# First down-projection pass rewritten with 64-row PE tiles into two PSUM bank pairs, with evacuation moved to VectorE

A Trainium2 kernel in raw Bass, reviewed for correctness before it was run.

## The reference

~~~python
import math
import jax
import jax.numpy as jnp
from jax import lax
import numpy as np
D_MODEL = 2048
BATCH = 1
SEQ = 256
DEPTH = 1
HEAD_DIM = 64
SCALE = HEAD_DIM ** -0.5
Q_BLOCK = 128
NORM_EPS = 1e-6
NEG = -1e30
TINY = 1e-30
DIL_GROUPS = ((128, 1), (512, 4), (2048, 16))
N_DIL_GROUPS = 3
A_HEADS = 8
A_WIDTH = A_HEADS * HEAD_DIM
B_HEADS = 16
B_KV_GROUPS = 2
B_HEADS_PER_GROUP = B_HEADS // B_KV_GROUPS
CMP_LEN = 32
CMP_STRIDE = 16
CMP_HIDDEN = 256
SEL_LEN = 64
SEL_TOPK = 16
SEL_LOCAL = 2
FORCED_SCORE = 1e6
WIN = 512
B_WIDTH = B_HEADS * HEAD_DIM
C_HEADS = 8
C_VDIM = 2 * HEAD_DIM
C_WIDTH = C_HEADS * C_VDIM
N_BUCKETS = 32
BIAS_MAX_DIST = 2048
N_BIAS_A = N_DIL_GROUPS * A_HEADS
N_BIAS_HEADS = N_BIAS_A + B_HEADS + C_HEADS
D_FF = 4 * D_MODEL
N_BRANCHES = 3
IN_SPLITS = (
    3 * N_DIL_GROUPS * A_HEADS * HEAD_DIM,
    B_HEADS * HEAD_DIM,
    6 * B_KV_GROUPS * HEAD_DIM,
    3 * B_HEADS,
    C_HEADS * 2 * HEAD_DIM,
    C_HEADS * 2 * HEAD_DIM,
    C_HEADS * C_VDIM,
    N_BRANCHES * D_MODEL,
)
IN_COLS = sum(IN_SPLITS)
IN_OFFSETS = tuple(int(v) for v in np.cumsum(IN_SPLITS)[:-1])
kernel_name = "hybrid_gated_dilated_nsa_diff_block"
def rms_norm(x, gain):
    xf = x.astype(jnp.float32)
    y = xf * lax.rsqrt(jnp.mean(xf * xf, axis=-1, keepdims=True) + NORM_EPS)
    return (y * gain.astype(jnp.float32)).astype(x.dtype)
def masked_softmax(logits, mask):
    logits = jnp.where(mask, logits, NEG)
    m = jnp.max(logits, axis=-1, keepdims=True)
    e = jnp.where(mask, jnp.exp(logits - m), 0.0)
    s = jnp.maximum(jnp.sum(e, axis=-1, keepdims=True), TINY)
    return e / s, (m + jnp.log(s))[..., 0]
def t5_bucket(dist):
    exact = N_BUCKETS // 2
    d = jnp.maximum(dist, 0)
    logd = jnp.log(jnp.maximum(d, 1).astype(jnp.float32) / exact)
    far = exact + (logd / math.log(BIAS_MAX_DIST / exact) * (N_BUCKETS - exact)).astype(jnp.int32)
    return jnp.where(d < exact, d, jnp.minimum(far, N_BUCKETS - 1))
def sweep_query_blocks(block_fn, seq):
    out = lax.map(block_fn, jnp.arange(seq // Q_BLOCK))
    out = jnp.moveaxis(out, 0, 1)
    return out.reshape((out.shape[0], seq) + out.shape[3:])
def dilated_attention(q, k, v, rel_a):
    seq = q.shape[1]
    def block(bi):
        t = bi * Q_BLOCK + jnp.arange(Q_BLOCK)
        qb = lax.dynamic_slice_in_dim(q, bi * Q_BLOCK, Q_BLOCK, axis=1)
        outs, lses = [], []
        for g, (win, dil) in enumerate(DIL_GROUPS):
            offs = jnp.arange(win // dil + 1) * dil
            idx = t[:, None] - offs[None, :]
            valid = idx >= 0
            idx = jnp.maximum(idx, 0)
            kg = k[:, :, g][:, idx]
            vg = v[:, :, g][:, idx]
            logits = jnp.einsum("bqhd,bqjhd->bhqj", qb[:, :, g], kg).astype(jnp.float32) * SCALE
            bias = rel_a[t5_bucket(offs), g].T.astype(jnp.float32)
            p, lse = masked_softmax(logits + bias[None, :, None, :], valid[None, None])
            outs.append(jnp.einsum("bhqj,bqjhd->bqhd", p.astype(v.dtype), vg))
            lses.append(jnp.transpose(lse, (0, 2, 1)))
        wts = jax.nn.softmax(jnp.stack(lses, axis=0), axis=0).astype(v.dtype)
        return (wts[0][..., None] * outs[0] + wts[1][..., None] * outs[1]
                + wts[2][..., None] * outs[2])
    return sweep_query_blocks(block, seq)
def nsa_attention(q, kv, gates, cmp_k_pos, cmp_v_pos, cmp_k_w1, cmp_k_w2, cmp_v_w1, cmp_v_w2, rel_b):
    bsz, seq = q.shape[:2]
    G, Hg, hd = B_KV_GROUPS, B_HEADS_PER_GROUP, HEAD_DIM
    qg = q.reshape(bsz, seq, G, Hg, hd)
    k_cmp, v_cmp, k_sel, v_sel, k_win, v_win = [kv[:, :, i] for i in range(6)]
    t_all = jnp.arange(seq)
    n_cmp = (seq - CMP_LEN) // CMP_STRIDE + 1
    starts = jnp.arange(n_cmp) * CMP_STRIDE
    cidx = starts[:, None] + jnp.arange(CMP_LEN)[None, :]
    def compress(kx, pos, w1, w2):
        blocks = kx[:, cidx] + pos[None, None, :, None, :]
        blocks = jnp.transpose(blocks, (0, 1, 3, 2, 4)).reshape(bsz, n_cmp, G, CMP_LEN * hd)
        return jax.nn.gelu(blocks @ w1) @ w2
    kc = compress(k_cmp, cmp_k_pos, cmp_k_w1, cmp_k_w2)
    vc = compress(v_cmp, cmp_v_pos, cmp_v_w1, cmp_v_w2)
    cmask = (starts + CMP_LEN - 1)[None, :] <= t_all[:, None]
    logits_c = jnp.einsum("bsghd,bngd->bghsn", qg, kc).astype(jnp.float32) * SCALE
    p_cmp, _ = masked_softmax(logits_c, cmask)
    o_cmp = jnp.einsum("bghsn,bngd->bsghd", p_cmp.astype(v_cmp.dtype), vc)
    n_sel = seq // SEL_LEN
    top = min(SEL_TOPK, n_sel)
    bstart = jnp.arange(n_sel) * SEL_LEN
    overlap = ((starts[:, None] < bstart[None, :] + SEL_LEN)
               & (starts[:, None] + CMP_LEN > bstart[None, :])).astype(jnp.float32)
    score = jnp.einsum("bghsn,nj->bgsj", p_cmp, overlap)
    cur = t_all // SEL_LEN
    back = cur[:, None] - jnp.arange(n_sel)[None, :]
    forced = (jnp.arange(n_sel)[None, :] == 0) | ((back >= 0) & (back < SEL_LOCAL))
    score = jnp.where(forced, FORCED_SCORE, score)
    score = jnp.where(bstart[None, :] <= t_all[:, None], score, NEG)
    _, sel_idx = lax.top_k(score, top)
    k_blk = jnp.transpose(k_sel.reshape(bsz, n_sel, SEL_LEN, G, hd), (0, 3, 1, 2, 4))
    v_blk = jnp.transpose(v_sel.reshape(bsz, n_sel, SEL_LEN, G, hd), (0, 3, 1, 2, 4))
    bidx = jnp.arange(bsz)[:, None, None, None]
    gidx = jnp.arange(G)[None, :, None, None]
    rel_bg = jnp.transpose(rel_b, (1, 0, 2))
    def sel_block(bi):
        qs = bi * Q_BLOCK
        t = qs + jnp.arange(Q_BLOCK)
        qb = lax.dynamic_slice_in_dim(qg, qs, Q_BLOCK, axis=1)
        ib = lax.dynamic_slice_in_dim(sel_idx, qs, Q_BLOCK, axis=2)
        kb = k_blk[bidx, gidx, ib].reshape(bsz, G, Q_BLOCK, top * SEL_LEN, hd)
        vb = v_blk[bidx, gidx, ib].reshape(bsz, G, Q_BLOCK, top * SEL_LEN, hd)
        kpos = (ib[..., None] * SEL_LEN + jnp.arange(SEL_LEN)).reshape(bsz, G, Q_BLOCK, top * SEL_LEN)
        dist = t[None, None, :, None] - kpos
        bias = rel_bg[gidx, t5_bucket(dist)]
        logits = (jnp.einsum("bqghd,bgqkd->bghqk", qb, kb).astype(jnp.float32) * SCALE
                  + jnp.transpose(bias, (0, 1, 4, 2, 3)).astype(jnp.float32))
        p, _ = masked_softmax(logits, (dist >= 0)[:, :, None])
        return jnp.einsum("bghqk,bgqkd->bqghd", p.astype(vb.dtype), vb)
    o_sel = sweep_query_blocks(sel_block, seq)
    kw = jnp.pad(k_win, ((0, 0), (WIN, 0), (0, 0), (0, 0)))
    vw = jnp.pad(v_win, ((0, 0), (WIN, 0), (0, 0), (0, 0)))
    def win_block(bi):
        qs = bi * Q_BLOCK
        t = qs + jnp.arange(Q_BLOCK)
        qb = lax.dynamic_slice_in_dim(qg, qs, Q_BLOCK, axis=1)
        kb = lax.dynamic_slice_in_dim(kw, qs, Q_BLOCK + WIN, axis=1)
        vb = lax.dynamic_slice_in_dim(vw, qs, Q_BLOCK + WIN, axis=1)
        kpos = qs - WIN + jnp.arange(Q_BLOCK + WIN)
        dist = t[:, None] - kpos[None, :]
        valid = (dist >= 0) & (dist < WIN) & (kpos[None, :] >= 0)
        bias = jnp.transpose(rel_b[t5_bucket(dist)], (2, 3, 0, 1)).astype(jnp.float32)
        logits = jnp.einsum("bqghd,bkgd->bghqk", qb, kb).astype(jnp.float32) * SCALE + bias
        p, _ = masked_softmax(logits, valid)
        return jnp.einsum("bghqk,bkgd->bqghd", p.astype(vb.dtype), vb)
    o_win = sweep_query_blocks(win_block, seq)
    shp = (bsz, seq, B_HEADS, hd)
    out = (gates[..., 0:1] * o_cmp.reshape(shp) + gates[..., 1:2] * o_sel.reshape(shp)
           + gates[..., 2:3] * o_win.reshape(shp))
    return out.reshape(bsz, seq, B_WIDTH)
def diff_attention(q, k, v, lam_vecs, sub_gain, rel_c, lam_init):
    bsz, seq = q.shape[:2]
    lv = lam_vecs.astype(jnp.float32)
    lam = jnp.exp(jnp.sum(lv[0] * lv[1])) - jnp.exp(jnp.sum(lv[2] * lv[3])) + lam_init
    kpos = jnp.arange(seq)
    def block(bi):
        t = bi * Q_BLOCK + jnp.arange(Q_BLOCK)
        qb = lax.dynamic_slice_in_dim(q, bi * Q_BLOCK, Q_BLOCK, axis=1)
        dist = t[:, None] - kpos[None, :]
        bias = jnp.transpose(rel_c[t5_bucket(dist)], (2, 0, 1)).astype(jnp.float32)
        logits = jnp.einsum("bqhcd,bkhcd->bchqk", qb, k).astype(jnp.float32) * SCALE + bias
        p, _ = masked_softmax(logits, dist >= 0)
        attn = p[:, 0] - lam * p[:, 1]
        return jnp.einsum("bhqk,bkhd->bqhd", attn.astype(v.dtype), v)
    o = sweep_query_blocks(block, seq)
    o = rms_norm(o, sub_gain) * (1.0 - lam_init)
    return o.reshape(bsz, seq, C_WIDTH)
def setup_inputs(seed: int = 0) -> dict:
    key = jax.random.key(seed)
    ks = jax.random.split(key, 24)
    f32 = jnp.float32
    L = DEPTH
    def w(k, shape, fan_in):
        return jax.random.normal(k, shape, f32) * fan_in ** -0.5
    def gain(k, shape):
        return 1.0 + 0.02 * jax.random.normal(k, shape, f32)
    return {
        "x": jax.random.normal(ks[0], (BATCH, SEQ, D_MODEL), f32),
        "rel_bias": 0.2 * jax.random.normal(ks[1], (N_BUCKETS, N_BIAS_HEADS), f32),
        "w_in": w(ks[2], (L, D_MODEL, IN_COLS), D_MODEL),
        "cmp_k_pos": 0.2 * jax.random.normal(ks[3], (L, CMP_LEN, HEAD_DIM), f32),
        "cmp_v_pos": 0.2 * jax.random.normal(ks[4], (L, CMP_LEN, HEAD_DIM), f32),
        "cmp_k_w1": w(ks[5], (L, CMP_LEN * HEAD_DIM, CMP_HIDDEN), CMP_LEN * HEAD_DIM),
        "cmp_k_w2": w(ks[6], (L, CMP_HIDDEN, HEAD_DIM), CMP_HIDDEN),
        "cmp_v_w1": w(ks[7], (L, CMP_LEN * HEAD_DIM, CMP_HIDDEN), CMP_LEN * HEAD_DIM),
        "cmp_v_w2": w(ks[8], (L, CMP_HIDDEN, HEAD_DIM), CMP_HIDDEN),
        "diff_lambda": 0.1 * jax.random.normal(ks[9], (L, 4, HEAD_DIM), f32),
        "diff_norm": gain(ks[10], (L, C_VDIM)),
        "w_branch_a": w(ks[11], (L, A_WIDTH, D_MODEL), A_WIDTH),
        "w_branch_b": w(ks[12], (L, B_WIDTH, D_MODEL), B_WIDTH),
        "w_branch_c": w(ks[13], (L, C_WIDTH, D_MODEL), C_WIDTH),
        "w_out": w(ks[14], (L, D_MODEL, D_MODEL), D_MODEL),
        "norm_mix_pre": gain(ks[15], (L, D_MODEL)),
        "norm_mix_post": gain(ks[16], (L, D_MODEL)),
        "norm_mlp_pre": gain(ks[17], (L, D_MODEL)),
        "norm_mlp_post": gain(ks[18], (L, D_MODEL)),
        "w_up": w(ks[19], (L, D_MODEL, D_FF), D_MODEL),
        "w_down": w(ks[20], (L, D_FF, D_MODEL), D_FF),
    }
def reference(x, rel_bias, w_in, cmp_k_pos, cmp_v_pos, cmp_k_w1, cmp_k_w2, cmp_v_w1, cmp_v_w2,
              diff_lambda, diff_norm, w_branch_a, w_branch_b, w_branch_c, w_out,
              norm_mix_pre, norm_mix_post, norm_mlp_pre, norm_mlp_post, w_up, w_down):
    bsz, seq, _ = x.shape
    rel_a = rel_bias[:, :N_BIAS_A].reshape(N_BUCKETS, N_DIL_GROUPS, A_HEADS)
    rel_b = rel_bias[:, N_BIAS_A:N_BIAS_A + B_HEADS].reshape(N_BUCKETS, B_KV_GROUPS, B_HEADS_PER_GROUP)
    rel_c = rel_bias[:, N_BIAS_A + B_HEADS:]
    for l in range(DEPTH):
        lam_init = 0.8 - 0.6 * math.exp(-0.3 * l)
        h = rms_norm(x, norm_mix_pre[l])
        proj = h @ w_in[l]
        a_qkv, b_q, b_kv, b_gate, c_q, c_k, c_v, m_gate = jnp.split(proj, IN_OFFSETS, axis=-1)
        a = a_qkv.reshape(bsz, seq, 3, N_DIL_GROUPS, A_HEADS, HEAD_DIM)
        o_a = dilated_attention(a[:, :, 0], a[:, :, 1], a[:, :, 2], rel_a).reshape(bsz, seq, A_WIDTH)
        o_b = nsa_attention(b_q.reshape(bsz, seq, B_HEADS, HEAD_DIM),
                            b_kv.reshape(bsz, seq, 6, B_KV_GROUPS, HEAD_DIM),
                            jax.nn.sigmoid(b_gate.reshape(bsz, seq, B_HEADS, 3)),
                            cmp_k_pos[l], cmp_v_pos[l], cmp_k_w1[l], cmp_k_w2[l],
                            cmp_v_w1[l], cmp_v_w2[l], rel_b)
        o_c = diff_attention(c_q.reshape(bsz, seq, C_HEADS, 2, HEAD_DIM),
                             c_k.reshape(bsz, seq, C_HEADS, 2, HEAD_DIM),
                             c_v.reshape(bsz, seq, C_HEADS, C_VDIM),
                             diff_lambda[l], diff_norm[l], rel_c, lam_init)
        g = jax.nn.sigmoid(m_gate.reshape(bsz, seq, N_BRANCHES, D_MODEL))
        mixed = (g[:, :, 0] * (o_a @ w_branch_a[l]) + g[:, :, 1] * (o_b @ w_branch_b[l])
                 + g[:, :, 2] * (o_c @ w_branch_c[l]))
        x = x + rms_norm(mixed @ w_out[l], norm_mix_post[l])
        h = rms_norm(x, norm_mlp_pre[l])
        u = jnp.square(jax.nn.relu(h @ w_up[l]))
        x = x + rms_norm(u @ w_down[l], norm_mlp_post[l])
    return x
_drawn_inputs = setup_inputs
def setup_inputs(seed=0):
    import zlib
    import numpy as np
    out = dict(_drawn_inputs(seed))
    spreads = {}
    factors = {'cmp_k_pos': 78.403,
     'diff_lambda': 3.712,
     'diff_norm': 3.6,
     'norm_mix_post': 10.626,
     'norm_mlp_pre': 36.152,
     'norm_mlp_post': 60.346,
     'cmp_v_pos': 2.842}
    for name, (base, spread) in spreads.items():
        noise = np.random.default_rng([zlib.crc32(name.encode()), seed]).standard_normal(out[name].shape)
        drawn = base * np.exp(spread * noise) if base else spread * noise
        out[name] = jnp.asarray(drawn.astype(out[name].dtype))
    for name, factor in factors.items():
        out[name] = (out[name] * factor).astype(out[name].dtype)
    return out
~~~

## The kernel before

This version passed the check below.

Parts that the change does not touch are left out, as marked.

~~~python
import math
from collections import namedtuple
from contextlib import ExitStack
import concourse.bass as bass
from concourse import mybir
from concourse.alu_op_type import AluOpType as ALU
F32 = mybir.dt.float32
F32R = mybir.dt.float32r
ACT = mybir.ActivationFunctionType
AX = mybir.AxisListType.X
P = 128
D = 2048
SEQ = 256
HD = 64
DFF = 8192
KC = D // P
W = 512
UR = 2
RING = 4
LEAD = 3
EPS = 1e-6
SCALE = HD ** -0.5
TINY = 1e-30
NEG = -1e30
LAM_INIT = 0.8 - 0.6
NCMP = 15
CSTRIDE = 16
A_Q, A_K, A_V = 0, 1536, 3072
B_Q, B_KV = 4608, 5632
C_Q, C_K, C_V = 6448, 7472, 8496
M_G = 9520
B_LAST = 304
CH = KC // UR
ORDER = [("qk_a", 6, CH), ("v_a", 3, CH), ("q_b", 2, CH), ("kv_b", 2, CH), ("qk_c", 4, CH), ("v_c", 2, CH),
         ("gate", 12, CH), ("branch", 4, 10), ("out", 4, CH),
         ("up0", 8, CH), ("down0", 4, 16), ("up1", 8, CH), ("down1", 4, 16)]
U0, C0 = {}, {}
_u = _c0 = 0
for _n, _c, _k in ORDER:
    U0[_n], C0[_n] = _u, _c0
    _u += _c * _k
    _c0 += 3 * _c if _n == "branch" else _c
UNITS = _u
UNITS_BEFORE_BRANCH = U0["branch"]
V_OF = {"gate": 0, "branch": 6, "out": 2, "down1": 2}
S_OF = {"branch": 0, "out": 2, "down1": 2, "gate": 2, "up0": 2, "up1": 2}
T_OF = {"v_a": 0, "v_c": 0, "gate": 0, "out": 0, "down0": 0, "down1": 0}
V0, S0, T0 = {}, {}, {}
_v = _s = _t = 0
for _n, _c, _k in ORDER:
    V0[_n], S0[_n], T0[_n] = _v, _s, _t
    _v += _c * V_OF.get(_n, 1)
    _s += _c * S_OF.get(_n, 1)
    _t += _c * T_OF.get(_n, 1)
STORE_AT = 3
Pair = namedtuple("Pair", "kind s t o q_tile k_tile row row_step out first last")
def attention_pairs():
    pairs = []
    for k in range(4):
        for g in range(3):
            pairs.append(Pair("a", 9 * k + g, 9 * k + 9 + g, 9 * k + 10 + g, 4 * g + k, 4 * g + k, 8 * g + 2 * k, 1,
                              k, g == 0, g == 2))
    for q in range(16):
        h, br = q // 2, q % 2
        pairs.append(Pair("b", 38 + 3 * q, 41 + 3 * q, 44 + 3 * q, h, h // 4 + 2 * br, 24 + 2 * h, 1,
                          4 + h, br == 0, br == 1))
    for h in range(8):
        pairs.append(Pair("c", 89 + 5 * h, 94 + 5 * h, 99 + 5 * h, h, h, 40 + h, 0, 12 + h, True, True))
    return pairs
PAIRS = attention_pairs()
NA, NAB, NPAIR = 12, 28, 36
XS = U0["q_b"]
NSLOT = UNITS_BEFORE_BRANCH - XS
S_SLOT = {pr.s: p for p, pr in enumerate(PAIRS)}
T_SLOT = {pr.t: p for p, pr in enumerate(PAIRS)}
O_SLOT = {pr.o: p for p, pr in enumerate(PAIRS)}
EXP_SLOT = {(pr.s + 2 if pr.kind == "a" else pr.s): p for p, pr in enumerate(PAIRS)}
SCALE_SLOT = {(pr.s + 5 if pr.kind == "a" else pr.s + 1): p for p, pr in enumerate(PAIRS)}
STAGE_T = {12: 6, 21: 7, 30: 8, 34: 9, 42: 10, 49: 11, 57: 12, 66: 13}
STAGE_CHUNK = {6: 0, 7: 1, 10: 4, 11: 5, 12: 6, 13: 7}
BLOCKS_AT = [92, 93, 97, 98, 102, 103, 107, 108]
B0 = 150
C_AT = [2, 3, 4, 5]
C_BANKS = [7, 5]
SPLIT_AT = [2, 2, 3, 4, 5, 6, 16, 16, 17, 17]
SLOT_BANKS = [0, 1, 6]
O_BANK = 7
# ... lines 88 to 93 left out
FIRST = "first"
MID_ORDER = [(0, 0), (0, 1), (1, 0), (1, 1), (0, 2), (1, 2), (0, 3), (1, 3)]
MID_READY = {tb: n + 1 for n, tb in enumerate(MID_ORDER)}
class Pos:
# ... lines 98 to 105 left out
    def loads(self):
# ... lines 107 to 109 left out
        return self.i * (16 * (self.per // RING)) + r
def wait(eng, sem, value):
    if not (isinstance(value, int) and value <= 0):
        eng.wait_ge(sem, value)
def trunk(nc, x, rel_bias, w_in, cmp_k_pos, cmp_v_pos, cmp_k_w1, cmp_k_w2, cmp_v_w1, cmp_v_w2, diff_lambda,
          diff_norm, w_branch_a, w_branch_b, w_branch_c, w_out, norm_mix_pre, norm_mix_post, norm_mlp_pre,
          norm_mlp_post, w_up, w_down, identity, bucket_onehot, distance_mask, block_mask, out):
    bias_table = nc.dram_tensor("bias_table", (48, 512), F32, kind="Internal").ap()
    gate_dram = nc.dram_tensor("gate_dram", (P, 12, 1024), F32, kind="Internal").ap()
# ... lines 119 to 121 left out
    def sem(name):
        if name not in sems:
            sems[name] = ctx.enter_context(nc.semaphore(name))
# ... lines 125 to 227 left out
    ps = ctx.enter_context(nc.psum_tensor("ps", [P, 8, 512], F32))
    T_BANK = 6
# ... lines 230 to 234 left out
    BR_UNITS = [2, 4, 4]
    BR_KC = [0, 4, 12]
    LATE_DST = {6: (q_b, 0), 7: (q_b, 4), 8: (cmp_t, 0), 9: (k_b, 0), 10: (q_c, 0), 11: (k_c, 0), 12: (q_c, 4),
                13: (k_c, 4)}
    QUERIES = {"a": q_a, "b": q_b, "c": q_c}
    KEYS = {"a": k_a, "b": k_b, "c": k_c}
# ... lines 241 to 253 left out
    def _(sp):
# ... lines 255 to 298 left out
        def load_gates(n, b):
            sp.wait_ge(sem("gates_stored"), 16 * (4 * b + n + 1))
            wait(sp, sem("merge_done"), n - 1)
            sp.dma_start(gates_in[:, n % 2, b, :, :].rearrange("p t n -> p (t n)"), gate_dram[:, 4 * b + n, :]
                         ).then_inc(sem(f"gates_loaded{n % 2}_{b}"), 16)
# ... lines 304 to 323 left out
        def up(h, i):
            for c in range(2):
                chunk(Pos(U0[f"up{h}"] + CH * c, 2 * CH, i), w_up_v, 0, CH, i * (2 * W) + (h * DFF // 2 + W * c))
        def down(h, i):
            chunk(Pos(U0[f"down{h}"], 16, i), w_down_v, 32 * h, 16, i * W)
        for h in range(2):
# ... lines 330 to 340 left out
    def _(pool):
# ... lines 342 to 354 left out
        for p, pr in enumerate(PAIRS):
            for d in range(2):
                m = 2 * p + d
                wait(pool, sem("logits_ready"), m - 3)
                pool.dma_start(bias[:, m % 4, :], hankel[pr.row + pr.row_step * d]).then_inc(
                    sem(f"bias_loaded{m % 4}"), 16)
# ... lines 361 to 373 left out
        pool.wait_ge(sem("gates_stored"), 16 * 12)
        pool.dma_start(gain_row[:, :], bass.AP(norm_mix_post.tensor, 0, [[0, P], [1, D]])).then_inc(sem("gain_loaded"), 16)
        pool.wait_ge(sem("merge_done"), 4)
        for t in range(2):
            pool.dma_start(mid[:, t, :], x[0, t * P:(t + 1) * P, :]).then_inc(sem("x_again"), 16)
        pool.wait_ge(sem("evac_v"), V0["up0"])
        pool.dma_start(gain_row[:, :], bass.AP(norm_mlp_post.tensor, 0, [[0, P], [1, D]])).then_inc(sem("gain_loaded"), 16)
    @block.tensor
    def _(pe):
        def unit(u, slot, hi, lo, kc, pair, cols=W, first=False, last=False, free=None):
            pe.wait_ge(sem("lo_ready"), u.count(1))
            for t in range(2):
                if free is not None:
                    for name, value in free[t]:
                        wait(pe, sem(name), value)
                acc = ps[:, 2 * pair + t, 0:cols]
                for k in range(UR):
                    tok = slice(t * P, (t + 1) * P)
                    a, b = first and k == 0, last and k == UR - 1
                    pe.matmul(acc, hi[:, kc + k, tok], w_hi[:, slot, k, 0:cols], start=a, stop=False)
                    pe.matmul(acc, hi[:, kc + k, tok], w_lo[:, slot, k, 0:cols], start=False, stop=False)
                    mm = pe.matmul(acc, lo[:, kc + k, tok], w_hi[:, slot, k, 0:cols], start=False, stop=b)
                if last and t == 0:
                    mm.then_inc(sem("half_done"), 1)
            mm.then_inc(sem("unit_used"), 1)
        def chunk(u, n, hi, lo, kc, pair, cols=W, s0=0, between=(), free=None, before_last=None, ends=True):
            for j in range(n):
                if before_last and j == n - 2:
                    before_last()
                unit(u + j, (s0 + j) % RING, hi, lo, kc + UR * j, pair, cols, j == 0, ends and j == n - 1,
                     free if j == 0 else None)
                if j == 1:
                    for f in between:
                        f()
        def half_pass(u, n, hi, lo, kc, t, first=0, before=None, free=()):
            for name, value in free:
                wait(pe, sem(name), value)
            tok = slice(t * P, (t + 1) * P)
            for j in range(first, n):
                if before and j in before:
                    before[j]()
                pe.wait_ge(sem("lo_ready"), (u + j).count(1))
                slot, c = (u + j).k % RING, kc + UR * j
                for k in range(UR):
                    a, b = j == 0 and k == 0, j == n - 1 and k == UR - 1
                    pe.matmul(ps[:, t, :], hi[:, c + k, tok], w_hi[:, slot, k, :], start=a, stop=False)
                    pe.matmul(ps[:, t, :], hi[:, c + k, tok], w_lo[:, slot, k, :], start=False, stop=False)
                    mm = pe.matmul(ps[:, t, :], lo[:, c + k, tok], w_hi[:, slot, k, :], start=False, stop=b)
                if t == 0 and j == n - 1:
                    mm.then_inc(sem("half_done"), 1)
                if t == 1:
                    mm.then_inc(sem("unit_used"), 1)
        def transposed(t, source, ready):
            for name, value in ready:
                wait(pe, sem(name), value)
            wait(pe, sem("tevac_v"), t.count())
            wait(pe, sem("tevac_s"), t.count())
            for q in range(4):
                for h in range(2):
                    tr = pe.transpose(ps[:, T_BANK + q // 2, 256 * (q % 2) + P * h:256 * (q % 2) + P * h + P],
                                      source(q, h), ident[:, :])
            tr.then_inc(sem("transposed"), 1)
        def first_chunk(k, u, src, ready, free, also=None):
            def pair(g):
                ready(g)
                wait(pe, sem(f"h_lo{k}"), 2 * (g - 3))
                for c in range(2):
                    for t in range(2):
# ... lines 442 to 461 left out
        def bias_table_product():
            pe.wait_ge(sem("const_loaded"), 16 * 6)
            pe.matmul(ps[0:48, 6, :], rel[:, :], onehot[:, :], start=True, stop=True).then_inc(sem("table_mm"), 1)
        def stage_tiles(slot):
            return lambda q, h: stage[:, slot, h, q * P:(q + 1) * P]
        def pair_free(name, n, i=0):
            per = 2 if name.startswith("qk") else 1
            return [[("evac_v", Pos(V0[name] + n, per, i).count())], [("evac_s", Pos(S0[name] + n, per, i).count())]]
        def tiles_out(t, slot, name, n, per=0, i=0):
            e, es = Pos(V0[name] + n, per, i), Pos(S0[name] + n, per, i)
            return lambda: transposed(t, stage_tiles(slot), [("evac_v", e.count()), ("evac_s", es.count())])
        def qk(name, i, between):
            chunk(Pos(U0[name], 2 * CH, i), CH, h_hi, h_lo, 0, 0, between=between, free=pair_free(name, -1, i))
            chunk(Pos(U0[name] + CH, 2 * CH, i), CH, h_hi, h_lo, 0, 1, free=pair_free(name, 0, i),
                  between=[tiles_out(Pos(T0[name], 2, i), 0, name, 1, 2, i)])
        def values(name, i, between=()):
            chunk(Pos(U0[name], CH, i), CH, h_hi, h_lo, 0, 0, between=between, free=pair_free(name, 0, i))
        first_chunk(0, Pos(U0["qk_a"]), x_in, lambda g: pe.wait_ge(sem(f"x_loaded{g // 2}"), 16), None,
# ... lines 480 to 492 left out
        def slot_half(n, t):
            c, s = divmod(n, CH)
            cols = B_LAST if c == 3 else W
            pe.wait_ge(sem("lo_ready"), XS + n + 1)
            if s == 0:
                if c == 0:
                    pe.wait_ge(sem(("evac_v", "evac_s")[t]), (V0, S0)[t]["q_b"])
                elif t:
                    name, value = taken(c - 1, 0)
                    pe.wait_ge(sem(name), value)
                elif c == 1:
                    pe.wait_ge(sem("tevac_v"), 6)
                    pe.wait_ge(sem("tevac_s"), 6)
                else:
                    name, value = taken(c - 2, 1)
                    pe.wait_ge(sem(name), value)
            acc, tok, slot = ps[:, slot_bank(c, t), 0:cols], slice(t * P, (t + 1) * P), n % RING
            for k in range(UR):
# ... lines 511 to 565 left out
        def outputs(p):
# ... lines 567 to 576 left out
            else:
# ... lines 578 to 580 left out
                for s in range(2):
                    for d in range(2):
                        pt = p_t[:, 2 * (p % 2) + d, :]
                        mm = pe.matmul(ps[64 * d:64 * d + 64, bank, P * s:2 * P], value(p, s, d),
                                       pt[:, 0:2 * P] if s == 0 else pt[:, 2 * P:3 * P],
                                       start=pr.first and s == 0, stop=pr.last and s == 1)
            mm.then_inc(sem("pv_done"), 1)
        def compress_first(v):
            if v == 0:
# ... lines 590 to 593 left out
            for c in range(KC):
                strip = slice(32 * (c % 4), 32 * (c % 4) + 32)
                mm = pe.matmul(ps[strip, 2 + v, 0:256], blocks_t[:, v, c, :], (w1k, w1v)[v][:, c, :],
                               start=c < 4, stop=c >= KC - 4)
            mm.then_inc(sem("hidden_rows"), 1)
        def hidden_transposes():
            pe.wait_ge(sem("hidden_copied"), 1)
# ... lines 601 to 605 left out
        def compress2():
# ... lines 607 to 611 left out
            for g in range(2):
                for hc in range(2):
                    mm = pe.matmul(ps[:, 3, 64 + 64 * g:128 + 64 * g],
                                   hid_v[:, hc, g, :, :].rearrange("p a n -> p (a n)"), w2v[:, hc, :],
                                   start=hc == 0, stop=hc == 1)
            mm.then_inc(sem("compressed_mm"), 1)
        def cmp_scores():
            pe.wait_ge(sem("compressed"), 1)
            pe.wait_ge(sem("o_split_lo"), 6)
            for t in range(2):
                for h in range(8):
                    mm = pe.matmul(ps[:, 4 + t, 2 * NCMP * h:2 * NCMP * (h + 1)], q_b[:, h, t * P:(t + 1) * P],
                                   kc_diag[:, h // 4, :, :].rearrange("p a n -> p (a n)"), start=True, stop=True)
            mm.then_inc(sem("cmp_scores"), 1)
        def cmp_transposes():
            pe.wait_ge(sem("cmp_probs"), 1)
# ... lines 628 to 633 left out
        def cmp_outputs():
            pe.wait_ge(sem("cmp_pt_copied"), 1)
            for h in range(8):
                q, e = h // 2, h % 2
                mm = pe.matmul(ps[:, 2 + h // 2, 256 * (h % 2):256 * (h % 2) + 256],
                               vc_diag[:, q // 2, 2 * e:2 * e + 2, :].rearrange("p a n -> p (a n)"),
                               cmp_pt[:, 2 * q:2 * q + 2, :].rearrange("p a n -> p (a n)"), start=True, stop=True)
            mm.then_inc(sem("cmp_pv"), 1)
        def output_transposes(j):
            pe.wait_ge(sem("c_ready"), 1)
            pe.wait_ge(sem("pt_copied1"), NPAIR)
            pe.wait_ge(sem("o_taken"), 20)
            wait(pe, sem("o_split_lo"), j + 1 if j >= 2 else 0)
            for c in range(2):
                for t in range(2):
# ... lines 649 to 669 left out
            if n in S_SLOT:
                scores(S_SLOT[n])
            for f in pe_steps.get(n - B0, ()):
                f()
        pe.wait_ge(sem("o_split_lo"), 10)
        pe.wait_ge(sem("evac_s"), S0["branch"])
        for n in range(4):
            for b in range(3):
                before = sum(BR_UNITS[:b])
                t = Pos(T0["branch"] + n - 1)
                between = [] if (n == 0 or b != 1) else [
                    lambda t=t, n=n: transposed(t, lambda q, h: br_stage[:, (n - 1) % 2, h, q * P:(q + 1) * P],
                                                [("merge_done", n)])]
                chunk(Pos(U0["branch"] + 10 * n + before), BR_UNITS[b], o_hi, o_lo, BR_KC[b], b,
                      s0=(10 * n + before) % RING, between=between,
                      free=[[("evac_v", V0["branch"] + 2 * (3 * n + b - 3) + 1 + h if n else 0)] for h in range(2)])
        def plain(name, i, n, hi, lo, between=(), before_last=None):
            if name.startswith("down") and isinstance(i, int):
                free = [[("evac_s", S0[name] - 3)], [("evac_s", S0[name] - 2)]]
            elif name == "out" and isinstance(i, int):
                free = [[("evac_v", V0[name] - 5)], [("evac_v", V0[name] - 4)]]
            elif name in ("out", "down1"):
                free = [[("evac_v", Pos(V0[name] + h, 2, i).count(-1))] for h in range(2)]
            else:
                free = [[("evac_v", Pos(V0[name], 1, i).count())], [("evac_s", Pos(S0[name], 1, i).count())]]
            chunk(Pos(U0[name], n, i), n, hi, lo, 0, 0, free=free, between=between, before_last=before_last)
        plain("out", 0, CH, h_hi, h_lo, [lambda: transposed(
            Pos(T0["branch"] + 3), lambda q, h: br_stage[:, 1, h, q * P:(q + 1) * P], [("merge_done", 4)])],
            before_last=lambda: pe.wait_ge(sem("tevac_v"), T0["out"]))
        with pe.Fori(1, 3) as i:
            plain("out", i, CH, h_hi, h_lo)
        def mid_pair(n):
            halves, g = ([n // 4], n % 4) if n < 8 else ([0, 1], n - 4)
            for t in halves:
                pe.wait_ge(sem("mid_ready"), MID_READY[t, g // 2])
            wait(pe, sem("h_lo2"), 2 * (n - 3))
            for c in range(2):
                for t in halves:
                    kc = 2 * g + c
                    tr = pe.transpose(ps[:, 2 + g % 4, 256 * c + P * t:256 * c + P * t + P],
                                      mid[:, t, kc * P:(kc + 1) * P], ident[:, :])
            tr.then_inc(sem("h_t2"), 1)
        u3 = Pos(U0["out"] + 3 * CH)
        chunk(u3, 4, h_hi, h_lo, 0, 0, free=[[("evac_v", V0["out"] + 5 + t)] for t in range(2)], ends=False)
        half_pass(u3, CH, h_hi, h_lo, 0, 0, 4)
        half_pass(u3, CH, h_hi, h_lo, 0, 1, 4, {7: lambda: [mid_pair(0), mid_pair(1)]})
        def up_first():
            u = Pos(U0["up0"])
            for t in range(2):
                for j in range(4):
                    pe.wait_ge(sem("h_lo2"), 2 * (4 * t + j) + 2)
                    pe.wait_ge(sem("lo_ready"), (u + j).count(1))
                    if j == 0:
                        pe.wait_ge(sem("evac_v"), V0["up0"] - 1 + t)
                        pe.wait_ge(sem("evac_s"), S0["up0"] - 1 + t)
                    for k in range(UR):
                        kc, tok = UR * j + k, slice(t * P, (t + 1) * P)
                        pe.matmul(ps[:, t, :], h_hi[:, kc, tok], w_hi[:, j, k, :], start=kc == 0, stop=False)
                        pe.matmul(ps[:, t, :], h_hi[:, kc, tok], w_lo[:, j, k, :], start=False, stop=False)
                        mm = pe.matmul(ps[:, t, :], h_lo[:, kc, tok], w_hi[:, j, k, :], start=False, stop=False)
                    if t == 1:
                        mm.then_inc(sem("unit_used"), 1)
                    for n in ({0: [2], 1: [3], 2: [4, 5]}, {0: [6], 1: [7], 2: [8], 3: [9]})[t].get(j, ()):
                        mid_pair(n)
            for j in range(4, CH):
                pe.wait_ge(sem("h_lo2"), 2 * (j + 4) + 2)
                unit(u + j, j % RING, h_hi, h_lo, UR * j, 0, W, False, j == CH - 1)
                if j + 2 < CH:
                    mid_pair(j + 6)
        def up_tiles(name, c, i):
            e = Pos(V0[name] + c + 1, 2, i)
            return lambda: transposed(Pos(T0[name] + c, 2, i), lambda q, h: up_stage[:, c % 2, h, q * P:(q + 1) * P],
                                      [("evac_v", e.count())])
        def up(name, i, between):
            for c in range(2):
                e = Pos(S0[name] + 2 * (c - 2), 4, i)
                free = [[("evac_s", e.count(1 + h))] for h in range(2)]
                if isinstance(i, int):
                    free = [[("evac_v", V0[name])], [("evac_s", S0[name])]] if c == 0 else None
                if name == "up0" and isinstance(i, int) and c == 0:
                    up_first()
                    continue
                chunk(Pos(U0[name] + CH * c, 2 * CH, i), CH, h_hi, h_lo, 0, c, free=free,
                      between=between if c == 0 else [up_tiles(name, 0, i)])
        for h in range(2):
            up(f"up{h}", 0, ())
            with pe.Fori(1, 4) as i:
                up(f"up{h}", i, [up_tiles(f"up{h}", -1, i)])
            plain(f"down{h}", 0, 16, u_hi, u_lo, [up_tiles(f"up{h}", -1, 4)],
                  before_last=lambda h=h: pe.wait_ge(sem("tevac_v"), T0[f"down{h}"]))
            with pe.Fori(1, 4 - h) as i:
                plain(f"down{h}", i, 16, u_hi, u_lo)
        u3 = Pos(U0["down1"] + 48)
        chunk(u3, 12, u_hi, u_lo, 0, 0, free=[[("evac_v", V0["down1"] + 5 + t)] for t in range(2)], ends=False)
        half_pass(u3, 16, u_hi, u_lo, 0, 0, 12)
        half_pass(u3, 16, u_hi, u_lo, 0, 1, 12)
        pe.wait_ge(sem("unit_used"), UNITS)
    @block.scalar
    def _(act):
        def split(u, slot):
            if isinstance(u.count(), int) and u.count() >= UNITS:
                return
            act.wait_ge(sem(f"raw_loaded{slot}"), u.loads())
            wait(act, sem("unit_used"), u.count(1 - RING))
            act.activation(w_hi[:, slot, :, :], raw[:, slot, :, :], ACT.Copy).then_inc(sem("hi_ready"), 1)
        def chunk(u, n, s0=0, after=None, early=None):
            for j in range(n):
# ... lines 777 to 779 left out
                for f in (after or {}).get(j, ()):
                    f()
        def copy_out(dst, pair, e, scale=None):
            u_done, count = e
            act.wait_ge(sem("unit_used"), u_done)
            act.activation(dst, ps[:, 2 * pair + 1, 0:dst.shape[-1]], ACT.Copy,
                           scale=1.0 if scale is None else scale).then_inc(sem("evac_s"), 1)
        def t_out(t, dst):
            act.wait_ge(sem("transposed"), t.count(1))
            act.activation(dst, ps[:, T_BANK + 1, :].rearrange("p (a n) -> p a n", a=2), ACT.Copy).then_inc(
                sem("tevac_s"), 1)
        def t_split(t, dst, scale=1.0):
# ... lines 792 to 799 left out
        def first_chunk(k, u, src, ready):
# ... lines 801 to 814 left out
            for j in range(CH):
# ... lines 816 to 819 left out
                ready(b)
                wait(act, sem(f"squared{k}"), j)
                square(k, t, slice(b, b + 1), src[:, t, W * b:W * b + W]).then_inc(sem(f"squared{k}"), 1)
            root_step(k)
        for dst, src in ((rows64[0:16, :], norm_mix_pre.rearrange("l (c p) -> (l c) p", p=P)),
# ... lines 825 to 832 left out
        rstd_s = rstd[:, 0, 1:2]
        def tiles(t, dst, first):
            return {2: [lambda: t_out(t, dst[:, bass.ds(first + 2, 2), :])]}
        def qk(name, i, q_dst, k_dst, after):
# ... lines 837 to 979 left out
        def product_squares(name, k, i):
            for t in range(2):
                if k == 1:
                    if t == 0:
                        act.wait_ge(sem("half_done"), Pos(C0[name], 1, i).count(1))
                    else:
                        act.wait_ge(sem("unit_used"), Pos(U0[name], CH, i).count(CH))
                    src = ps[:, t, :]
                else:
                    act.wait_ge(sem("evac_v"), Pos(V0[name] + t + 1, 2, i).count())
                    src = y[:, t, bass.ds(i * W, W)]
                act.wait_ge(sem("evac_s"), Pos(S0[name] + t, 2, i).count())
                square(k, t, bass.ds(i, 1), src).then_inc(sem("evac_s"), 1)
        def out_chunk(i):
            chunk(Pos(U0["out"], CH, i), CH, early=lambda: product_squares("out", 1, i),
# ... lines 995 to 1000 left out
        def out_squares(t):
            if t == 0:
                act.wait_ge(sem("half_done"), C0["out"] + 4)
            else:
                act.wait_ge(sem("unit_used"), U0["up0"])
            act.wait_ge(sem("evac_s"), S0["up0"] - 2 + t)
            square(1, t, slice(3, 4), ps[:, t, :]).then_inc(sem("evac_s"), 1)
        def half_root(k, t, steps):
            act.wait_ge(sem(f"rstd_steps{k}"), steps)
            act.activation(root[:, k, t:t + 1], mean[:, k, t:t + 1], ACT.Sqrt).then_inc(sem(f"root{k}"), 1)
        def mid_pair(n):
            halves, g = (slice(P * (n // 4), P * (n // 4) + P), n % 4) if n < 8 else (slice(0, SEQ), n - 4)
            act.wait_ge(sem("h_t2"), n + 1)
            for c in range(2):
                kc = 2 * g + c
                act.activation(h_hi[:, kc, halves], ps[:, 2 + g % 4, 256 * c + halves.start:256 * c + halves.stop],
                               ACT.Copy, scale=columns[:, 16 + kc:17 + kc]).then_inc(sem("h_hi2"), 1)
        def mid_square(n):
            t, b = MID_ORDER[n]
            act.wait_ge(sem("mid_ready"), n + 1)
            wait(act, sem("squared2"), n)
            square(2, t, slice(b, b + 1), mid[:, t, W * b:W * b + W]).then_inc(sem("squared2"), 1)
        u3, u4 = Pos(U0["out"] + 3 * CH), Pos(U0["up0"])
        for j in range(5):
# ... lines 1025 to 1045 left out
            if j - 2 < 8:
                mid_square(j - 2)
        root_step(2)
        act.wait_ge(sem("rstd_steps2"), 7)
        def up(name, i, h):
            u, t = Pos(U0[name], 2 * CH, i), Pos(T0[name], 2, i)
            def relu(c):
                act.wait_ge(sem("half_done"), Pos(C0[name] + c + 1, 2, i).count())
                act.activation(up_stage[:, c, 0, :], ps[:, 2 * c, :], ACT.Relu, scale=rstd[:, 2, 0:1]).then_inc(sem("evac_s"), 1)
                act.wait_ge(sem("unit_used"), (u + CH * (c + 1)).count())
                act.activation(up_stage[:, c, 1, :], ps[:, 2 * c + 1, :], ACT.Relu, scale=rstd[:, 2, 1:2]).then_inc(sem("evac_s"), 1)
            if not (name == "up0" and isinstance(i, int)):
                chunk(u, CH, after={2: [lambda: t_split(t + (-1), u_hi[:, bass.ds(i * 8 - 4, 4), :])]}
                      if not isinstance(i, int) else None)
            relu(0)
            chunk(u + CH, CH, after={2: [lambda: t_split(t, u_hi[:, bass.ds(i * 8, 4), :])]})
            relu(1)
        def down(h, i):
            u = Pos(U0[f"down{h}"], 16, i)
            chunk(u, 16, after={2: [lambda: t_split(Pos(T0[f"down{h}"] - 1), u_hi[:, 28:32, :])]}
                  if isinstance(i, int) and i == 0 else None)
            if h == 0:
                act.wait_ge(sem("unit_used"), u.count(16))
                act.activation(y[:, 1, bass.ds(i * W, W)], ps[:, 1, :], ACT.Copy).then_inc(sem("evac_s"), 1)
            else:
                product_squares("down1", 3, i)
        for h in range(2):
            up(f"up{h}", 0, h)
            with act.Fori(1, 4) as i:
                up(f"up{h}", i, h)
            down(h, 0)
            with act.Fori(1, 4 - h) as i:
                down(h, i)
        u3 = Pos(U0["down1"] + 48)
        for j in range(13):
            split(u3 + (j + LEAD), (j + LEAD) % RING)
        for t in range(2):
            act.wait_ge(sem("evac_v"), V0["down1"] + 7 + t)
            act.wait_ge(sem("evac_s"), S0["down1"] + 6 + t)
            square(3, t, slice(3, 4), y[:, t, 3 * W:4 * W]).then_inc(sem("evac_s"), 1)
            act.wait_ge(sem("rstd_steps3"), 7 * t + 2)
            act.activation(root[:, 3, t:t + 1], mean[:, 3, t:t + 1], ACT.Sqrt).then_inc(sem("root3"), 1)
    @block.vector
    def _(dve):
        def split(u, slot):
            if isinstance(u.count(), int) and u.count() >= UNITS:
                return
            dve.wait_ge(sem("hi_ready"), u.count(1))
            wait(dve, sem("unit_used"), u.count(1 - RING))
            dve.tensor_tensor(w_lo[:, slot, :, :], raw[:, slot, :, :], w_hi[:, slot, :, :].bitcast(F32),
                              ALU.subtract).then_inc(sem("lo_ready"), 1)
        def chunk(u, n, s0=0, after=None, early=None):
            for j in range(n):
# ... lines 1099 to 1101 left out
                for f in (after or {}).get(j, ()):
                    f()
        def copy_out(dst, pair, half_done, scale=None):
            dve.wait_ge(sem("half_done"), half_done)
            src = ps[:, 2 * pair, 0:dst.shape[-1]]
            if scale is None:
# ... lines 1108 to 1127 left out
        done = {}
        def rstd_first(k, name, value):
            dve.wait_ge(sem(name), value)
            chain(f"rstd_steps{k}", [
                lambda: dve.tensor_reduce(ssq[:, k, :], ssq_parts[:, k, :, :], AX, ALU.add),
# ... lines 1133 to 1492 left out
        def half_first(t):
            dve.wait_ge(sem("evac_s"), S0["up0"] - 1 + t)
            chain("rstd_steps1", [
                lambda: dve.tensor_reduce(ssq[:, 1, t:t + 1], ssq_parts[:, 1, t, :], AX, ALU.add),
# ... lines 1497 to 1506 left out
        def last_gained(t):
            if t == 0:
                dve.wait_ge(sem("half_done"), C0["out"] + 4)
            else:
                dve.wait_ge(sem("unit_used"), U0["up0"])
            dve.tensor_tensor(y[:, t, 3 * W:4 * W], ps[:, t, :], gain_row[:, 3 * W:4 * W], ALU.mult).then_inc(
                sem("evac_v"), 1)
        def mid_part(n):
            t, b = MID_ORDER[n]
            if b == 3:
                dve.wait_ge(sem("evac_v"), V0["up0"] - 1 + t)
            else:
                dve.wait_ge(sem("evac_v"), V0["up0"] - 2)
            cols = slice(W * b, W * b + W)
            dve.scalar_tensor_tensor(mid[:, t, cols], y[:, t, cols], rstd[:, 1, t:t + 1], mid[:, t, cols],
# ... lines 1522 to 1563 left out
        def up(name, i):
            u, t, es = Pos(U0[name], 2 * CH, i), Pos(T0[name], 2, i), Pos(S0[name], 4, i)
            def square(c):
                dve.wait_ge(sem("evac_s"), es.count(2 * c + 2))
                dve.tensor_tensor(up_stage[:, c, :, :], up_stage[:, c, :, :], up_stage[:, c, :, :], ALU.mult).then_inc(
                    sem("evac_v"), 1)
            def group(t, first):
                return {2: [lambda: t_split(t, u_lo[:, bass.ds(first, 4), :], u_hi[:, bass.ds(first, 4), :])]}
            if not (name == "up0" and isinstance(i, int)):
                chunk(u, CH, after=None if isinstance(i, int) else group(t + (-1), i * 8 - 4))
            square(0)
            chunk(u + CH, CH, after=group(t, i * 8))
            square(1)
        def gained(i):
            dve.wait_ge(sem("evac_s"), Pos(S0["down1"] + 2, 2, i).count())
            part = y[:, :, bass.ds(i * W, W)]
            dve.tensor_tensor(part, part, gain_row[:, bass.ds(i * W, W)].rearrange("p (a n) -> p a n", a=1)
                              .to_broadcast([P, 2, W]), ALU.mult).then_inc(sem("gained"), 1)
        def down(h, i):
            u = Pos(U0[f"down{h}"], 16, i)
            after = {}
            if isinstance(i, int) and i == 0:
                after[2] = [lambda: t_split(Pos(T0[f"down{h}"] - 1), u_lo[:, 28:32, :], u_hi[:, 28:32, :])]
            elif h == 1:
                after[3] = [lambda: gained(i - 1)]
            def evacuate(t):
                if h == 0:
                    copy_out(y[:, 0, bass.ds(i * W, W)], 0, Pos(C0["down0"], 1, i).count(1))
                    return
                if t == 0:
                    dve.wait_ge(sem("half_done"), Pos(C0["down1"], 1, i).count(1))
                else:
                    dve.wait_ge(sem("unit_used"), u.count(16))
                part = y[:, t, bass.ds(i * W, W)]
                dve.tensor_tensor(part, ps[:, t, :], part, ALU.add).then_inc(sem("evac_v"), 1)
            chunk(u, 16, after=after, early=lambda: evacuate(0))
            if h == 1:
                evacuate(1)
        for h in range(2):
            up(f"up{h}", 0)
            with dve.Fori(1, 4) as i:
                up(f"up{h}", i)
            down(h, 0)
            if h == 1:
                dve.wait_ge(sem("gain_loaded"), 32)
            with dve.Fori(1, 4 - h) as i:
                down(h, i)
        u3 = Pos(U0["down1"] + 48)
        for j in range(13):
            split(u3 + (j + LEAD), (j + LEAD) % RING)
            if j == 3:
                gained(2)
        dve.wait_ge(sem("gained"), 3)
        for t in range(2):
            if t == 0:
                dve.wait_ge(sem("half_done"), C0["down1"] + 4)
            else:
                dve.wait_ge(sem("unit_used"), UNITS)
            part = y[:, t, 3 * W:4 * W]
            dve.tensor_tensor(part, ps[:, t, :], part, ALU.add).then_inc(sem("evac_v"), 1)
            dve.wait_ge(sem("evac_v"), V0["down1"] + 7 + t)
            dve.tensor_tensor(last_y[:, t, :], part, gain_row[:, 3 * W:4 * W], ALU.mult).then_inc(sem("gained"), 1)
            dve.wait_ge(sem("evac_s"), S0["down1"] + 7 + t)
            a, b, c, n, q = (v[:, 3, t:t + 1] for v in (inv, newton, rstd, mean, ssq))
            chain("rstd_steps3", [
# ... lines 1629 to 1661 left out
_INS = ["x", "rel_bias", "w_in", "cmp_k_pos", "cmp_v_pos", "cmp_k_w1", "cmp_k_w2", "cmp_v_w1", "cmp_v_w2",
        "diff_lambda", "diff_norm", "w_branch_a", "w_branch_b", "w_branch_c", "w_out", "norm_mix_pre",
        "norm_mix_post", "norm_mlp_pre", "norm_mlp_post", "w_up", "w_down"]
def kernel(**inputs):
# ... lines 1666 to 1672 left out
    for name, a in given.items():
        arrays[f"in_{name}_dram"] = a
        args.append(nc.dram_tensor(f"in_{name}_dram", a.shape, mybir.dt.from_np(a.dtype), kind="ExternalInput").ap())
    args.append(nc.dram_tensor("out_0_dram", (1, SEQ, D), F32, kind="ExternalOutput").ap())
# ... lines 1677 to 1680 left out
~~~

## The change

The first half of the down projection (`down0`) splits each 128-row contraction into two 64-row tiles that can run side by side in the PE array. The lower rows accumulate in banks 0 and 1, the upper rows in banks 4 and 5. VectorE adds the two partial sums while it evacuates each token half into `y`. ScalarE drops its share of that evacuation, so the `evac_v` and `evac_s` counts per chunk become two and zero.

~~~diff
--- before.py
+++ after.py
@@ -41,10 +41,10 @@
     _u += _c * _k
     _c0 += 3 * _c if _n == "branch" else _c
 UNITS = _u
 UNITS_BEFORE_BRANCH = U0["branch"]
-V_OF = {"gate": 0, "branch": 6, "out": 2, "down1": 2}
-S_OF = {"branch": 0, "out": 2, "down1": 2, "gate": 2, "up0": 2, "up1": 2}
+V_OF = {"gate": 0, "branch": 6, "out": 2, "down0": 2, "down1": 2}
+S_OF = {"branch": 0, "out": 2, "down0": 0, "down1": 2, "gate": 2, "up0": 2, "up1": 2}
 T_OF = {"v_a": 0, "v_c": 0, "gate": 0, "out": 0, "down0": 0, "down1": 0}
 V0, S0, T0 = {}, {}, {}
 _v = _s = _t = 0
 for _n, _c, _k in ORDER:
@@ -404,8 +404,31 @@
                      free if j == 0 else None)
                 if j == 1:
                     for f in between:
                         f()
+        def row_unit(u, slot, kc, first=False, last=False, free=None):
+            pe.wait_ge(sem("lo_ready"), u.count(1))
+            for t in range(2):
+                if free is not None:
+                    for name, value in free[t]:
+                        wait(pe, sem(name), value)
+                tok = slice(t * P, (t + 1) * P)
+                for k in range(UR):
+                    a, b = first and k == 0, last and k == UR - 1
+                    for r in range(2):
+                        rows = slice(64 * r, 64 * r + 64)
+                        pe.matmul(ps[:, 4 * r + t, :], u_hi[rows, kc + k, tok], w_hi[rows, slot, k, :], start=a, stop=False)
+                    for r in range(2):
+                        rows = slice(64 * r, 64 * r + 64)
+                        pe.matmul(ps[:, 4 * r + t, :], u_hi[rows, kc + k, tok], w_lo[rows, slot, k, :], start=False,
+                                  stop=False)
+                    for r in range(2):
+                        rows = slice(64 * r, 64 * r + 64)
+                        mm = pe.matmul(ps[:, 4 * r + t, :], u_lo[rows, kc + k, tok], w_hi[rows, slot, k, :], start=False,
+                                       stop=b)
+                if last and t == 0:
+                    mm.then_inc(sem("half_done"), 1)
+            mm.then_inc(sem("unit_used"), 1)
         def half_pass(u, n, hi, lo, kc, t, first=0, before=None, free=()):
             for name, value in free:
                 wait(pe, sem(name), value)
             tok = slice(t * P, (t + 1) * P)
@@ -687,12 +710,19 @@
             if name.startswith("down") and isinstance(i, int):
                 free = [[("evac_s", S0[name] - 3)], [("evac_s", S0[name] - 2)]]
             elif name == "out" and isinstance(i, int):
                 free = [[("evac_v", V0[name] - 5)], [("evac_v", V0[name] - 4)]]
-            elif name in ("out", "down1"):
+            else:
                 free = [[("evac_v", Pos(V0[name] + h, 2, i).count(-1))] for h in range(2)]
-            else:
-                free = [[("evac_v", Pos(V0[name], 1, i).count())], [("evac_s", Pos(S0[name], 1, i).count())]]
+            if name == "down0":
+                for j in range(n):
+                    if before_last and j == n - 2:
+                        before_last()
+                    row_unit(Pos(U0[name], n, i) + j, j % RING, UR * j, j == 0, j == n - 1, free if j == 0 else None)
+                    if j == 1:
+                        for f in between:
+                            f()
+                return
             chunk(Pos(U0[name], n, i), n, hi, lo, 0, 0, free=free, between=between, before_last=before_last)
         plain("out", 0, CH, h_hi, h_lo, [lambda: transposed(
             Pos(T0["branch"] + 3), lambda q, h: br_stage[:, 1, h, q * P:(q + 1) * P], [("merge_done", 4)])],
             before_last=lambda: pe.wait_ge(sem("tevac_v"), T0["out"]))
@@ -744,9 +774,9 @@
             for c in range(2):
                 e = Pos(S0[name] + 2 * (c - 2), 4, i)
                 free = [[("evac_s", e.count(1 + h))] for h in range(2)]
                 if isinstance(i, int):
-                    free = [[("evac_v", V0[name])], [("evac_s", S0[name])]] if c == 0 else None
+                    free = [[("evac_v", V0[name] - 1 + t)] for t in range(2)] if c == 0 else None
                 if name == "up0" and isinstance(i, int) and c == 0:
                     up_first()
                     continue
                 chunk(Pos(U0[name] + CH * c, 2 * CH, i), CH, h_hi, h_lo, 0, c, free=free,
@@ -1063,12 +1093,9 @@
         def down(h, i):
             u = Pos(U0[f"down{h}"], 16, i)
             chunk(u, 16, after={2: [lambda: t_split(Pos(T0[f"down{h}"] - 1), u_hi[:, 28:32, :])]}
                   if isinstance(i, int) and i == 0 else None)
-            if h == 0:
-                act.wait_ge(sem("unit_used"), u.count(16))
-                act.activation(y[:, 1, bass.ds(i * W, W)], ps[:, 1, :], ACT.Copy).then_inc(sem("evac_s"), 1)
-            else:
+            if h == 1:
                 product_squares("down1", 3, i)
         for h in range(2):
             up(f"up{h}", 0, h)
             with act.Fori(1, 4) as i:
@@ -1586,20 +1613,20 @@
                 after[2] = [lambda: t_split(Pos(T0[f"down{h}"] - 1), u_lo[:, 28:32, :], u_hi[:, 28:32, :])]
             elif h == 1:
                 after[3] = [lambda: gained(i - 1)]
             def evacuate(t):
-                if h == 0:
-                    copy_out(y[:, 0, bass.ds(i * W, W)], 0, Pos(C0["down0"], 1, i).count(1))
-                    return
                 if t == 0:
-                    dve.wait_ge(sem("half_done"), Pos(C0["down1"], 1, i).count(1))
+                    dve.wait_ge(sem("half_done"), Pos(C0[f"down{h}"], 1, i).count(1))
                 else:
                     dve.wait_ge(sem("unit_used"), u.count(16))
                 part = y[:, t, bass.ds(i * W, W)]
+                if h == 0:
+                    dve.tensor_copy(part, ps[:, 4 + t, :])
+                    dve.tensor_tensor(part, ps[:, t, :], part, ALU.add).then_inc(sem("evac_v"), 1)
+                    return
                 dve.tensor_tensor(part, ps[:, t, :], part, ALU.add).then_inc(sem("evac_v"), 1)
             chunk(u, 16, after=after, early=lambda: evacuate(0))
-            if h == 1:
-                evacuate(1)
+            evacuate(1)
         for h in range(2):
             up(f"up{h}", 0)
             with dve.Fori(1, 4) as i:
                 up(f"up{h}", i)
~~~

## The check

The check is the build for the chip, then a run in the instruction-level simulator with its race detector on. The run must end, and the outputs must be finite and agree with the reference within bounds. The ways it can end:

A. it passes
B. a data race: two accesses to the same memory (SBUF, PSUM or DRAM) that nothing orders, a PSUM bank conflict among them
C. a semaphore race: a wait that different increments can meet, or an increment or clear that is not ordered with a wait and can change what the wait sees
D. deadlock or hang: instructions wait on each other for ever, whether the build finds the cycle, the simulator stops, or the run times out
E. NaN or inf turns up in an output or on the way
F. wrong values: finite, but they differ from the reference by more than the check allows
G. a read of memory that was never written or still holds another tile's data, or an access out of bounds
H. the build refuses the kernel: no space, an operand or instruction that the hardware rules do not allow, or a check of the builder such as low-precision accumulation
I. the chip stops the program with an error

## The review, before the run

**`y` inside `evacuate(t)`, h == 0.** This is the riskiest place. Two adjacent VectorE instructions share `part`:

`dve.tensor_copy(part, ps[:, 4 + t, :])`
`dve.tensor_tensor(part, ps[:, t, :], part, ALU.add).then_inc(sem("evac_v"), 1)`

The first writes 512 fp32 columns of `y`; the second reads and rewrites the same columns. The copy has no `then_inc`, and no wait stands between the two. Only VectorE program order relates them. The Trainium skill (VectorE page, on DRAIN) says this does not make a same-engine read-after-write safe, and that a semaphore does.

The kernel follows that rule elsewhere. In the `down1` tail, `dve.wait_ge(sem("evac_v"), V0["down1"] + 7 + t)` separates the add into `part` from the multiply that reads it, both on VectorE. `mid_part` waits on `evac_v`, which VectorE itself raises, and the statistics go through `chain`. The new pair has no such wait. It runs eight times, first at chunk 0 with t = 0.

The old `down1` add into `part` is different. Its earlier writer is a whole phase back, and PE's `evac_v` waits at the start of `up1` order it.

**Banks 4 and 5.** Their last users before `down0` are the branch products and the `mid_pair` transposes (`2 + g % 4`). `up_first` waits for `h_lo2` up to 2*(7+4)+2 = 24, which covers all twelve pairs before `down0`. Transposes use banks 6 and 7, and `up` uses 0 to 3. Safe.

**Row tiles against banks.** Rows 0–63 write only bank t, and rows 64–127 only bank 4 + t. Two row tiles never share a bank. Each bank gets one `start` (j = 0, k = 0) and one `stop` (j = 15, k = 1). Safe.

**PE against VectorE on banks.** `evacuate(0)` reads banks 4 and 0 while PE may write 5 and 1. `half_done` sits on the last t = 0 matmul, and matmuls finish in order. `evacuate(1)` waits for `u.count(16)`. Safe.

**Bank reuse in the loop.** `Pos(V0[name] + h, 2, i).count(-1)` at i = 1 gives V0+1 for t = 0 and V0+2 for t = 1, exactly chunk 0's two increments. At i = 0, `evac_s` S0−3 and S0−2 are the `up0` i = 3, c = 0 relus of banks 0 and 1. Safe.

**Counts.** VectorE raises `evac_v` 2 × 4 = 8 times in `down0`, matching `V_OF`. ScalarE raises `evac_s` zero times, matching `S_OF`. `up1` waits V0["up1"]−1+t, the last chunk's two evacuations. Later offsets are relative to the recomputed tables. No semaphore gained a second incrementing engine.

**Deadlock.** VectorE splits weights three units ahead, so PE can finish unit 15 before `evacuate(1)`. PE's next t = 1 wait is met by that evacuation. This is the order `down1` already used.

**Weights, u tiles and indices.** Slots stay `j % RING`, kc runs 0 to 31, and `unit_used` is raised on the final t = 1 matmul. `between` still follows unit 1, and `before_last` still precedes unit 14. `u_hi`, `u_lo` and `w_*` are sliced on the same rows for both operands.

**Build.** Each matmul has 64 contraction rows starting at partition 0 or 64, 128 output partitions and 512 fp32 columns in one bank. The add takes one PSUM input. Legal as far as can be seen.

**Numerics.** The contraction is the same, summed in two parts. Harmless if ordered.

The copy-then-add pair on `part` deserves the least trust. Nothing in the code orders it, and the race detector is on.

A 6%, B 87%, C 1%, D 1%, E 0.5%, F 2%, G 0.5%, H 2%, I 0%.

Forecast: B

## The result

The version failed with a data race.

~~~text
RaceCondition: Single-core race (core 0)
READ(y_134) without proper synchronization with prior op WRITE(y_134) which is DVE instruction #1110, but this READ is only synchronized with DVE instructions through #1107.
Prior Instruction I-14918 : DVE TensorCopy wait:S[half_done]>=56 out=[dt.float32@y_134_set:[[4096, 128], [1, 512]]] in=[dt.float32@ps_set+2048:[[4096, 128], [1, 512]]] 
Current Instruction I-14919 : DVE TensorTensor out=[dt.float32@y_134_set:[[4096, 128], [1, 512]]] in=[dt.float32@ps_set:[[4096, 128], [1, 512]], dt.float32@y_134_set:[[4096, 128], [1, 512]]] op=AluOpType.add  update:S[evac_v]++1
~~~

## The repair

A later version passed the same check. Against the failing version:

~~~diff
--- before.py
+++ after.py
@@ -1614,19 +1614,20 @@
             elif h == 1:
                 after[3] = [lambda: gained(i - 1)]
             def evacuate(t):
                 if t == 0:
                     dve.wait_ge(sem("half_done"), Pos(C0[f"down{h}"], 1, i).count(1))
                 else:
                     dve.wait_ge(sem("unit_used"), u.count(16))
                 part = y[:, t, bass.ds(i * W, W)]
                 if h == 0:
-                    dve.tensor_copy(part, ps[:, 4 + t, :])
+                    dve.tensor_copy(part, ps[:, 4 + t, :]).then_inc(sem("high_copied"), 1)
+                    dve.wait_ge(sem("high_copied"), Pos(t + 1, 2, i).count())
                     dve.tensor_tensor(part, ps[:, t, :], part, ALU.add).then_inc(sem("evac_v"), 1)
                     return
                 dve.tensor_tensor(part, ps[:, t, :], part, ALU.add).then_inc(sem("evac_v"), 1)
             chunk(u, 16, after=after, early=lambda: evacuate(0))
             evacuate(1)
         for h in range(2):
             up(f"up{h}", 0)
             with dve.Fori(1, 4) as i:
                 up(f"up{h}", i)
~~~

## Why

**The fault.** In the h == 0 branch of `evacuate(t)`, two neighbouring VectorE instructions share `part`:

`dve.tensor_copy(part, ps[:, 4 + t, :])`
`dve.tensor_tensor(part, ps[:, t, :], part, ALU.add).then_inc(sem("evac_v"), 1)`

The copy writes the upper-row partial sum into `y`. The add reads those same columns and writes them again. The copy raises no semaphore and the add waits for none, so only VectorE's program order connects them. The detector does not accept that order as synchronization.

**Reading the message.** The prior instruction waits for `S[half_done]>=56`. Summing the chunk counts of `ORDER`, with `branch` counted three times per chunk, gives `C0`:

- 6+3+2+2+4+2 = 19 before `gate`
- 31 before `branch`
- 43 before `out`
- 47 before `up0`
- 55 for `down0`

The wait `Pos(C0[f"down{h}"], 1, i).count(1)` at i = 0 is therefore 56. The body of `Pos` is left out; this reading of it follows its uses. The input `ps_set+2048` is 4 × 512 elements in, which is bank 4, and the output starts at element 0 of `y`. This is i = 0, t = 0, the first execution of the pair.

The copy is DVE instruction #1110. The add is synchronized with DVE only through #1107, so the copy's write is not covered. The printed add carries an update of `evac_v` and no wait. Which semaphore accounts for #1107 is not shown.

**How the change introduced it.** Before the change, each token half had one accumulating bank and one instruction moved it out. With the contraction split into banks `t` and `4 + t`, the change moved it out with two instructions, with an intermediate result in `y`. That intermediate dependence received no semaphore.

**The repair.** Two additions remove the fault:

- `.then_inc(sem("high_copied"), 1)` on the copy
- `dve.wait_ge(sem("high_copied"), Pos(t + 1, 2, i).count())` before the add

The wait values are t + 1 + 2i: 1 and 2 in chunk 0, 3 and 4 in chunk 1, 5 and 6, then 7 and 8. Copies occur once per t in each of four chunks, in that order, so each wait is met exactly when its own copy completes. The copy precedes the wait on the same engine, so the wait cannot block its own producer.

This cures the fault rather than silencing the check. The increment belongs to the producing instruction and the wait stands before the consumer. It orders the add's read of `part` and also its overwrite of `part`.

**What is unrelated.** The repair leaves the following untouched, and the repaired version passes with them:

- `row_unit`
- the new `V_OF` and `S_OF` entries
- the `free` lists in `plain` and `up`
- ScalarE's shorter `down`

The existing `down1` add into `part` has the same form but a far older writer. PE waits on `evac_v` at the start of `up1`, and VectorE later waits on PE's increments, so that read was already ordered.

**What the evidence does not settle.** The failing run stopped at the first pair, so the seven later pairs were not reported. By the code they have the same gap, and the repair covers all eight. No run shows what values the unrepaired pair would have produced.

## On a chip

Harm is possible but not shown for this exact pattern. The Trainium skill (VectorE page, on DRAIN) reports stale reads measured on trn2 between two consecutive VectorE instructions without a semaphore, which here would put old `y` data into a `down0` sum. The measured cases read a just-written tail or statistic at once, whereas here each column is read about one 512-column pass after it was written, so whether these reads would come back stale was not run.

## The review in hindsight

The forecast was right, for the reason the tool gave. The deciding step was to treat the new `tensor_copy` and `tensor_tensor` on `part` as a dependence needing its own semaphore: "The copy has no `then_inc`, and no wait stands between the two."

The comparison with the rest of the kernel confirmed it. The `down1` tail waits on VectorE's own `evac_v` between the add and the multiply that reads its result, so the file itself shows that program order was not relied on there. The review also separated the old `down1` add, whose writer is ordered through PE, from the new pair.

Its claim that the fault first occurs at chunk 0 with t = 0 agrees with `half_done>=56` and bank 4 in the message. The bank, row-tile and count checks found nothing, and the repaired version passes with those parts unchanged.

## What to carry to other kernels

When one evacuation instruction becomes two that pass an intermediate result through SBUF, look for an increment on the first and a wait before the second, even when both run on the same engine. In this kernel with hand-written semaphores, program order on VectorE did not satisfy the race detector for a read-after-write between two adjacent instructions. Count the new semaphore's waits over every loop trip, as with `t + 1 + 2i` here, so that no wait can be met before its own producer completes.
